# A change to a kernel

A Trainium2 kernel in Tile. Each change is traced through the code before it is run; then its result is given, and at the end why.

## The reference

~~~python
import math
import jax, jax.numpy as jnp
from jax import lax
import numpy as np
D_MODEL = 1024
BATCH = 1
SEQ = 1024
DEPTH = 1
S5_WIDTH = D_MODEL // 2
S5_GROUP = 16
S5_GROUPS = S5_WIDTH // S5_GROUP
S5_STATE = 64
ATTN_HEADS = 8
HEAD_DIM = 64
ATTN_WIDTH = ATTN_HEADS * HEAD_DIM
Q_BLOCK = 128
FFN_HIDDEN = int(math.ceil(8 * D_MODEL / 3 / 256)) * 256
N_ADA = 6
RMS_EPS = 1e-6
IN_SIZES = (S5_WIDTH, ATTN_WIDTH, ATTN_WIDTH, ATTN_WIDTH, D_MODEL, D_MODEL)
IN_SPLITS = tuple(int(s) for s in np.cumsum(IN_SIZES)[:-1])
IN_WIDTH = int(sum(IN_SIZES))
kernel_name = "hybrid_s5_stickbreaking_adaln_block"
def rmsnorm(x, g):
    xf = x.astype(jnp.float32)
    xf = xf * lax.rsqrt(jnp.mean(xf * xf, axis=-1, keepdims=True) + RMS_EPS)
    return (xf * g.astype(jnp.float32)).astype(x.dtype)
def modulate(h, shift, scale):
    return h * (1.0 + scale) + shift
def _linear_recurrence(e1, e2):
    a1, b1 = e1
    a2, b2 = e2
    return a2 * a1, a2 * b1 + b2
def s5_branch(u, lam_re, lam_im, log_dt, b_re, b_im, c_re, c_im, d_skip, w_glu, b_glu):
    bsz, seq, _ = u.shape
    uf = u.astype(jnp.float32).reshape(bsz, seq, S5_GROUPS, S5_GROUP)
    lam = lax.complex(lam_re.astype(jnp.float32), lam_im.astype(jnp.float32))
    dt = jnp.exp(log_dt.astype(jnp.float32))[:, None]
    lam_bar = jnp.exp(lam * dt)
    b = lax.complex(b_re.astype(jnp.float32), b_im.astype(jnp.float32))
    b_bar = ((lam_bar - 1.0) / lam)[..., None] * b
    bu = jnp.einsum('btgi,gpi->btgp', uf.astype(jnp.complex64), b_bar)
    a = jnp.broadcast_to(lam_bar, bu.shape)
    _, states = lax.associative_scan(_linear_recurrence, (a, bu), axis=1)
    cmat = lax.complex(c_re.astype(jnp.float32), c_im.astype(jnp.float32))
    y = jnp.einsum('btgp,gip->btgi', states, cmat).real + d_skip.astype(jnp.float32) * uf
    y = jax.nn.gelu(y.reshape(bsz, seq, S5_WIDTH))
    y = y * jax.nn.sigmoid(y @ w_glu.astype(jnp.float32) + b_glu.astype(jnp.float32))
    return y.astype(u.dtype)
def stick_breaking_attention(q, k, v):
    bsz, seq, _ = q.shape
    n_blocks = seq // Q_BLOCK
    scale = 1.0 / math.sqrt(HEAD_DIM)
    qh = q.astype(jnp.float32).reshape(bsz, n_blocks, Q_BLOCK, ATTN_HEADS, HEAD_DIM)
    qh = qh.transpose(1, 0, 3, 2, 4)
    kh = k.astype(jnp.float32).reshape(bsz, seq, ATTN_HEADS, HEAD_DIM).transpose(0, 2, 1, 3)
    vh = v.astype(jnp.float32).reshape(bsz, seq, ATTN_HEADS, HEAD_DIM).transpose(0, 2, 1, 3)
    starts = jnp.arange(n_blocks, dtype=jnp.int32) * Q_BLOCK
    key_pos = jnp.arange(seq, dtype=jnp.int32)[None, :]
    def one_block(args):
        qb, t0 = args
        z = jnp.einsum('bhqd,bhkd->bhqk', qb, kh) * scale
        q_pos = t0 + jnp.arange(Q_BLOCK, dtype=jnp.int32)[:, None]
        mask = key_pos < q_pos
        log_not = jnp.where(mask, jax.nn.log_sigmoid(-z), 0.0)
        suffix = lax.cumsum(log_not, axis=3, reverse=True) - log_not
        weights = jnp.where(mask, jnp.exp(jax.nn.log_sigmoid(z) + suffix), 0.0)
        return jnp.einsum('bhqk,bhkd->bhqd', weights, vh)
    out = lax.map(one_block, (qh, starts))
    out = out.transpose(1, 0, 3, 2, 4).reshape(bsz, seq, ATTN_WIDTH)
    return out.astype(q.dtype)
def setup_inputs(seed: int = 0) -> dict:
    key = jax.random.key(seed)
    ks = jax.random.split(key, 26)
    f32 = jnp.float32
    D, L, G, P, GS = D_MODEL, DEPTH, S5_GROUPS, S5_STATE, S5_GROUP
    def nrm(k, shape, s):
        return jax.random.normal(k, shape, f32) * s
    return {
        "x": nrm(ks[0], (BATCH, SEQ, D), 1.0),
        "c": nrm(ks[1], (BATCH, D), 1.0),
        "w_ada": nrm(ks[2], (L, D, N_ADA * D), 0.1 * D ** -0.5),
        "b_ada": nrm(ks[3], (L, N_ADA * D), 0.1),
        "norm1_g": 1.0 + nrm(ks[4], (L, D), 0.01),
        "w_in": nrm(ks[5], (L, D, IN_WIDTH), D ** -0.5),
        "lam_re": -0.5 + nrm(ks[6], (L, G, P), 0.01),
        "lam_im": jnp.pi * jnp.arange(P, dtype=f32)[None, None, :] + nrm(ks[7], (L, G, P), 0.01),
        "log_dt": jax.random.uniform(ks[8], (L, G), f32, math.log(1e-3), math.log(1e-1)),
        "b_re": nrm(ks[9], (L, G, P, GS), (2.0 * GS) ** -0.5),
        "b_im": nrm(ks[10], (L, G, P, GS), (2.0 * GS) ** -0.5),
        "c_re": nrm(ks[11], (L, G, GS, P), (2.0 * P) ** -0.5),
        "c_im": nrm(ks[12], (L, G, GS, P), (2.0 * P) ** -0.5),
        "d_skip": nrm(ks[13], (L, G, GS), 1.0),
        "w_glu": nrm(ks[14], (L, S5_WIDTH, S5_WIDTH), S5_WIDTH ** -0.5),
        "b_glu": nrm(ks[15], (L, S5_WIDTH), 0.02),
        "w_a": nrm(ks[16], (L, S5_WIDTH, D), S5_WIDTH ** -0.5),
        "w_b": nrm(ks[17], (L, ATTN_WIDTH, D), ATTN_WIDTH ** -0.5),
        "w_o": nrm(ks[18], (L, D, D), D ** -0.5),
        "norm2_g": 1.0 + nrm(ks[19], (L, D), 0.01),
        "w_ffn_gate": nrm(ks[20], (L, D, FFN_HIDDEN), D ** -0.5),
        "w_ffn_up": nrm(ks[21], (L, D, FFN_HIDDEN), D ** -0.5),
        "w_ffn_down": nrm(ks[22], (L, FFN_HIDDEN, D), FFN_HIDDEN ** -0.5),
        "norm_f_g": 1.0 + nrm(ks[23], (D,), 0.01),
    }
def reference(x, c, w_ada, b_ada, norm1_g, w_in, lam_re, lam_im, log_dt, b_re, b_im, c_re, c_im,
              d_skip, w_glu, b_glu, w_a, w_b, w_o, norm2_g, w_ffn_gate, w_ffn_up, w_ffn_down, norm_f_g):
    cond = jax.nn.silu(c)
    for l in range(DEPTH):
        mod = (cond @ w_ada[l] + b_ada[l])[:, None, :]
        sh1, sc1, g1, sh2, sc2, g2 = jnp.split(mod, N_ADA, axis=-1)
        h = modulate(rmsnorm(x, norm1_g[l]), sh1, sc1)
        proj = h @ w_in[l]
        u, q, k, v, gate_a, gate_b = jnp.split(proj, IN_SPLITS, axis=-1)
        y_a = s5_branch(u, lam_re[l], lam_im[l], log_dt[l], b_re[l], b_im[l], c_re[l], c_im[l],
                        d_skip[l], w_glu[l], b_glu[l]) @ w_a[l]
        y_b = stick_breaking_attention(q, k, v) @ w_b[l]
        merged = (jax.nn.sigmoid(gate_a) * y_a + jax.nn.sigmoid(gate_b) * y_b) @ w_o[l]
        x = x + g1 * merged
        h = modulate(rmsnorm(x, norm2_g[l]), sh2, sc2)
        ffn = (jax.nn.silu(h @ w_ffn_gate[l]) * (h @ w_ffn_up[l])) @ w_ffn_down[l]
        x = x + g2 * ffn
    return rmsnorm(x, norm_f_g)
_drawn_inputs = setup_inputs
def setup_inputs(seed=0):
    import zlib
    import numpy as np
    out = dict(_drawn_inputs(seed))
    spreads = {}
    factors = {'norm1_g': 8.0,
     'lam_re': 64.0,
     'lam_im': 64.0,
     'log_dt': 64.0,
     'b_re': 64.0,
     'b_im': 64.0,
     'c_re': 64.0,
     'c_im': 64.0,
     'd_skip': 2.8,
     'w_glu': 8.0,
     'b_glu': 64.0,
     'norm2_g': 32.291,
     'norm_f_g': 32.829}
    for name, (base, spread) in spreads.items():
        noise = np.random.default_rng([zlib.crc32(name.encode()), seed]).standard_normal(out[name].shape)
        drawn = base * np.exp(spread * noise) if base else spread * noise
        out[name] = __import__('jax').numpy.asarray(drawn.astype(out[name].dtype))
    for name, factor in factors.items():
        out[name] = (out[name] * factor).astype(out[name].dtype)
    return out
~~~

## The kernel

This version passes the check below. Parts that the changes do not touch are left out, as marked.

~~~python
import math
from contextlib import ExitStack
import concourse.bass as bass
import concourse.tile as tile
from concourse import mybir
from concourse._compat import with_exitstack
from concourse.masks import make_identity
F32 = mybir.dt.float32
F32R = mybir.dt.float32r
I32 = mybir.dt.int32
AF = mybir.ActivationFunctionType
ALU = mybir.AluOpType
PSUM = bass.MemoryType.PSUM
# ... lines 14 to 22 left out
class S5:
    def __init__(self, tc, pool, work, psum, ident, lam_reT, lam_imT, log_dtT, b_re, b_im, c_re, c_im, d_skip):
        self.tc, self.nc = tc, tc.nc
        self.pool, self.work, self.psum, self.ident = pool, work, psum, ident
        self.params(lam_reT, lam_imT, log_dtT, b_re, b_im, c_re, c_im, d_skip)
    def small(self, name):
        return self.pool.tile([128, 16], F32, name=name)
# ... lines 30 to 59 left out
    def params(self, lre, lim, ldt, b_re, b_im, c_re, c_im, d_skip):
# ... lines 61 to 67 left out
        dt, ar, th, n, r = (tmp() for _ in range(5))
# ... lines 69 to 172 left out
        ps = self.psum.tile([128, 512], F32, name="s5a")
        nc.tensor.transpose(ps[0:16, 0:32], dsk, self.ident[0:32, 0:32])
        nc.vector.tensor_copy(self.dT, ps[0:16, 0:32])
    def tables(self, m):
# ... lines 177 to 180 left out
        tc_ = work.tile([128, 4, 128], F32, name="tc", bufs=2)
        tn = work.tile([128, 4, 128], F32, name="tn", bufs=2)
        p1 = work.tile([128, 4, 64], F32, name="p1", bufs=1)
        p2 = work.tile([128, 4, 64], F32, name="p2", bufs=1)
# ... lines 185 to 198 left out
        for n in (1, 2, 4):
            src, dst = slice(8 - n, 8), slice(8 - 2 * n, 8 - n)
            sh = [128, 4, n, 16]
            self.cmul(gp, er[:, :, dst], ei[:, :, dst], er[:, :, src], ei[:, :, src],
# ... lines 203 to 206 left out
        for k, e in ((0, er), (1, ei)):
            ps = self.psum.tile([128, 512], F32, name="s5a")
            for r in range(4):
                nc.tensor.transpose(ps[:, 128 * r:128 * r + 128], e[:, r].rearrange("p j i -> p (j i)"), self.ident)
            nc.scalar.copy(inj[:, k].rearrange("p r q -> p (r q)"), ps)
# ... lines 212 to 224 left out
        rt = work.tile([16, 8, 128], F32, name="rt", bufs=1)
        bst = self.bst.rearrange("p r g i -> p (r g) i")
        for h in range(2):
            ps = self.psum.tile([128, 512], F32, name="s5a")
# ... lines 229 to 232 left out
            nc.scalar.copy(rt[:, 4 * h:4 * h + 4].rearrange("p g q -> p (g q)"), ps[0:16])
        dd = work.tile([16, 8, 16], F32, name="dd", bufs=1)
# ... lines 235 to 237 left out
        v.tensor_tensor(rt[:, :, 0:16], rt[:, :, 0:16], dd, ALU.add)
        tz = work.tile([128, 8, 128], F32, name="tz")
        gp.memset(tz, 0.0)
        for j in range(8):
            eng = nc.sync if j % 2 else nc.scalar
            eng.dma_start(out=tz[16 * j:16 * j + 16, :, 16 * j:128], in_=rt[:, :, 0:128 - 16 * j])
        return tc_, tn, inj, o, tz
    def run(self, m, tabs, u_src, y_dst):
# ... lines 246 to 252 left out
        ps = []
        for k in range(2):
            p = self.psum.tile([128, 4, 128], F32, name=f"s5s{k}", bufs=1)
# ... lines 256 to 259 left out
            ps.append(p)
# ... lines 261 to 270 left out
        tt(gi, m1, m2, ALU.subtract)
# ... lines 272 to 284 left out
        self.last = gp(m4[:, :, a], gr[:, :, a], tn[:, :, a], ALU.mult)
        for g in range(2):
            q = slice(64 * g, 64 * g + 64)
            tt(h[0:64, :, g, b], m1[q, :, a], m2[q, :, a], ALU.subtract)
            tt(h[64:128, :, g, b], m3[q, :, a], m4[q, :, a], ALU.add)
        y = work.tile([128, 8, 128], F32, name="y")
        for hf in range(2):
            p = self.psum.tile([128, 512], F32, name="s5a")
            for q in range(4):
                g = 4 * hf + q
                pq = p[:, 128 * q:128 * q + 128]
                self.last_mm = nc.tensor.matmul(pq, lhsT=tz[:, g], rhs=u[:, g], start=True, stop=False)
                nc.tensor.matmul(pq, lhsT=o[:, g, 1:9].rearrange("p e i -> p (e i)"), rhs=h[:, g // 2, g % 2],
                                 start=False, stop=True)
            nc.scalar.copy(y[:, 4 * hf:4 * hf + 4].rearrange("p g c -> p (g c)"), p)
        for j in range(8):
            eng = nc.sync if j % 2 else nc.scalar
            eng.dma_start(out=y_dst.rearrange("(g i) j c -> j i g c", i=16)[j], in_=y[16 * j:16 * j + 16])
# ... lines 303 to 308 stand in the diff
WEB, WRB, OSB, ZDVE, SPOOL, HD = (2, 2, 2, (), (0, 1, 2, 3, 4, 5, 6, 7), (0, 4))
PINS = (0, 10, 24, 32, 40, 48, 55, 60)
PRODUCTS = ((0, 0), (0, 1), (1, 0))
class Turns:
    def __init__(self, *pools):
        self.pools, self.n = pools, 0
    def tile(self, shape, dtype, name):
        self.n += 1
        pool, tag = self.pools[self.n % len(self.pools)]
        return pool.tile(shape, dtype, name=tag)
class Block:
    def __init__(self, tc, ins, out):
        self.tc, self.nc = tc, tc.nc
        self.i, self.out = ins, out
        self.turn = self.turn2 = self.turn3 = self.turn4 = 0
    def pool(self, name, bufs=1, space=None, side="left"):
        if space is None:
            return self.tc.tile_pool(name=name, bufs=bufs, side=side)
        return self.tc.tile_pool(name=name, bufs=bufs, space=space)
    def weight(self, src, scale=None, lo_eng=None, hi_eng=None, first=None, ring=None):
        nc = self.nc
        if ring is None:
            ring = self.wring[self.turn % len(self.wring)]
            self.turn += 1
        pool, tag = ring
        if tag == "wx":
            st = self.wring[0][0].tile([P, 1024], F32, name="ws", bufs=2)
        else:
            st = pool.tile([P, 1024], F32, name=tag + "s", bufs=2 if tag == "w" else 1)
        h = pool.tile([P, 1024], F32R, name=tag + "h")
        l = pool.tile([P, 1024], F32R, name=tag + "l")
        ld = nc.sync.dma_start(out=st.rearrange("p (a b) -> p a b", b=src.shape[-1]) if len(src.shape) == 3 else st, in_=src)
        if first is not None:
            self.after(ld, first)
        if scale is not None:
            sv = st.rearrange("p (a b) -> p a b", b=src.shape[-1]) if len(src.shape) == 3 else st
            nc.gpsimd.tensor_tensor(sv, sv, scale, ALU.mult)
        if hi_eng is None:
            nc.scalar.copy(h, st)
        else:
            hi_eng.tensor_scalar(h, st, 1.0, 0.0, ALU.mult, ALU.add)
        (lo_eng or nc.vector).tensor_tensor(l, st, h.bitcast(F32), ALU.subtract)
        return h, l
    def rstd(self, pool, ss, n):
# ... lines 353 to 356 left out
        nc.vector.tensor_scalar(v, ss, 1.0 / 1024.0, 1e-6, ALU.mult, ALU.add)
        self.after(nc.scalar.activation(y, v, AF.Ln), self.fence)
        nc.scalar.activation(y, y, AF.Exp, scale=-0.5)
# ... lines 360 to 363 left out
        return y
    def after(self, ins, first):
        self.tc.add_manual_dep(ins.ins, first.ins.name, mybir.DependencyInfo(mybir.DependencyClass.NoSync, mybir.DependencyReason.DATA),
                               reason="order")
    def exp_ln(self, first=None):
        ins = self.tc.keep_in_program_order(self.nc.scalar.preload_act_table_set("natural_log_exp_and_others"))
        if first is not None:
            self.after(ins, first)
# ... lines 372 to 377 stand in the diff
        nc.gpsimd.memset(mask, 0.0)
        nc.gpsimd.affine_select(out=mask, in_=mask, compare_op=ALU.is_gt, fill=MASKED, base=0,
# ... lines 380 to 402 stand in the diff
        x_v = i["x"].rearrange("o (t p) d -> p (o t) d", p=P)
# ... lines 404 to 456 stand in the diff
        n = kts * 3
        j = 0
        for k in range(kts):
            for a, b in PRODUCTS:
                self.nc.tensor.matmul(ps, lhsT=w[a][:, k], rhs=act[h][:, b, k], start=(j == 0), stop=(j == n - 1))
# ... lines 462 to 482 stand in the diff
                for k in range(KT):
                    for a, b in PRODUCTS:
                        nc.tensor.matmul(ps[:, 0:256], lhsT=self.hT[t // 4][:, a, k, P * (t % 4):P * (t % 4) + P],
                                         rhs=ws[k // 4][b][:, k % 4], start=(j == 0), stop=(j == 23))
# ... lines 487 to 493 stand in the diff
        nc = self.nc
        w = self.w3(self.weight(self.in_cols(2048 + 1024 * g + P * m), first=first, ring=ring, hi_eng=(HG & 1) and g and nc.gpsimd or None, lo_eng=(HG & 2) and g and nc.gpsimd or None))
        for h in range(2):
            ps = (mm or self.mm).tile([P, 512], F32, name="mm")
            self.project(ps, w, h, self.hT)
            st = gp.tile([P, 512], F32, name="gst")
            if h:
                nc.vector.tensor_copy(st, ps)
            else:
                nc.scalar.copy(st, ps)
            nc.sync.dma_start(out=self.gD[g, P * m:P * m + P, 512 * h:512 * h + 512], in_=st)
    def qk_proj(self, hp, qp, kp, first):
        nc = self.nc
        q = [qp.tile([P, 1024], F32R, name="q") for _ in range(2)]
        k = [kp.tile([P, 2, 1024], F32R, name="k") for _ in range(2)]
        A, B = slice(0, 64), slice(64, 128)
        wq = self.w3(self.weight(self.in_cols(512 + P * hp), first=first, lo_eng=nc.gpsimd, hi_eng=HQ and nc.gpsimd, ring=self.wring[0]))
        for h in range(2):
            ps = self.mm.tile([P, 512], F32, name="mm")
            self.project(ps, wq, h, self.hT)
            s = slice(512 * h, 512 * h + 512)
            for t, a, b in ((q[0], A, B), (q[1], B, A)):
                nc.scalar.activation(t[a, s], ps[a], AF.Copy, scale=0.125)
                nc.vector.scalar_tensor_tensor(t[b, s], ps[a], 0.125, t[a, s].bitcast(F32), ALU.mult, ALU.subtract)
        wk = self.w3(self.weight(self.in_cols(1024 + P * hp), first=first, lo_eng=nc.gpsimd, hi_eng=HQ and nc.gpsimd, ring=self.wring[0]))
        for h in range(2):
            ps = self.mm.tile([P, 512], F32, name="mm")
            self.project(ps, wk, h, self.hT)
            s = slice(512 * h, 512 * h + 512)
            nc.scalar.copy(k[0][:, 0, s], ps)
            nc.vector.tensor_tensor(k[0][:, 1, s], ps, k[0][:, 0, s].bitcast(F32), ALU.subtract)
            for t, a, b in ((k[1], A, B), (k[1], B, B), (k[0], B, A)):
                nc.sync.dma_start(out=t[a, :, s].bitcast(F32), in_=k[0][b, :, s].bitcast(F32))
        return q, k
    def scores(self, q, k, i, work):
# ... lines 529 to 531 left out
        for c in reversed(range(0, n, 512)):
# ... lines 533 to 536 left out
            a = work.tile([P, 512], F32, name="wa", bufs=8)[:, 0:e - c]
            s = work.tile([P, 512], F32, name="we", bufs=WEB)[:, 0:e - c]
            r = work.tile([P, 512], F32, name="wr", bufs=WRB)[:, 0:e - c]
# ... lines 540 to 543 left out
            if f:
# ... lines 545 to 547 left out
                else:
                    nc.scalar.copy(a[:, 0:f], z[:, 0:f])
            nc.vector.tensor_scalar(s.bitcast(I32), a.bitcast(I32), 0x7FFFFFFF, None, ALU.bitwise_and)
            nc.vector.tensor_scalar(r, a, 0.0, None, ALU.max)
            nc.scalar.activation(s, s, AF.Exp, scale=-1.0)
            nc.scalar.activation(s, s, AF.Ln, bias=1.0)
# ... lines 554 to 556 left out
            (nc.gpsimd if self.turn3 % 8 in SPOOL else nc.vector).tensor_tensor(a, a, r, ALU.subtract)
# ... lines 558 to 560 left out
    def head(self, hd, q, k, V, work, wt, keep=None):
        nc = self.nc
        for I in range(4):
            w = []
            for j in range(2):
                w.append(self.scores(q, k, 2 * I + j, work))
                self.marks.append(self.z_mm)
            av = self.avp.tile([P, 512], F32, name="av")[:, 0:256]
            nk = 2 * I + 2
            for kb in range(0, nk, 2):
                ps = self.wtp.tile([P, 2, 2, P], F32, name="wtp")
                last = kb + 2 == nk
                for d in range(2):
                    c = P * ((kb + d) % 4)
                    for j in range(2):
                        if last and d == 1 and j == 0:
# ... lines 577 to 580 left out
                parts = [(0, slice(0, 2)), (1, slice(1, 2))] if last else [(slice(0, 2), slice(0, 2))]
                self.turn4 += 1
                for d, j in parts:
                    if self.turn4 % 8 in HD:
                        nc.vector.tensor_copy(h[:, d, j], ps[:, d, j])
                    else:
                        nc.scalar.copy(h[:, d, j], ps[:, d, j])
                    nc.vector.tensor_tensor(l[:, d, j], ps[:, d, j], h[:, d, j].bitcast(F32), ALU.subtract)
                order = [(0, h), (1, h), (1, l), (0, l)] if last else [(0, h), (0, l), (1, h), (1, l)]
                for n, (d, x) in enumerate(order):
                    j = slice(1, 2) if last and d else slice(0, 2)
                    nc.tensor.matmul(av[:, P * j.start:256], lhsT=V[:, kb + d, hd % 2], rhs=x[:, d, j].rearrange("p j q -> p (j q)"),
                                     start=(kb == 0 and n == 0), stop=(last and n == 3))
# ... lines 594 to 596 left out
            os = work.tile([P, 2, 256], F32, name="os", bufs=OSB)[b]
            o = os[:, 1]
            nc.scalar.copy(o, av[a])
            nc.vector.tensor_tensor(o, av[b], o, ALU.add)
            if keep is None:
                hi, lo = os[:, 0].bitcast(F32R), o.bitcast(F32R)
            else:
                hi, lo = (keep[b, t, 256 * I:256 * I + 256] for t in range(2))
            nc.gpsimd.tensor_scalar(hi, o, 1.0, 0.0, ALU.mult, ALU.add)
            nc.gpsimd.tensor_tensor(lo, o, hi.bitcast(F32), ALU.subtract)
            if keep is None:
                nc.sync.dma_start(out=self.oD[64 * hd:64 * hd + 64, :, 256 * I:256 * I + 256], in_=os)
# ... lines 609 to 623 stand in the diff
        c = 2048 + 512 * n
        t = tp.tile([P, 1024], F32, name=tags[0])
        nc.sync.dma_start(out=t.rearrange("p (a b) -> p a b", a=2), in_=self.aD[:, n:n + 2])
        nc.sync.dma_start(out=row, in_=self.i["b_ada"][0, c:c + 1024].partition_broadcast(P))
        for j in range(2):
            js = slice(512 * j, 512 * j + 512)
            ps = pp.tile([P, 512], F32, name=tags[1])
            nc.tensor.matmul(ps, lhsT=self.ones, rhs=t[:, js], start=True, stop=True)
            nc.vector.tensor_tensor(row[:, js], ps, row[:, js], ALU.add)
    def ada_cols(self, const, tp, pp):
        nc = self.nc
        ps = pp.tile([P, 512], F32, name="pa")
        for a in range(2):
            t = tp.tile([P, 1024], F32, name="ac")
            nc.sync.dma_start(out=t.rearrange("p (a b) -> p a b", a=2), in_=self.aD[:, 2 + 2 * a:4 + 2 * a])
            for k in range(KT):
                nc.tensor.matmul(ps[:, 8 * a + k:8 * a + k + 1], lhsT=t[:, P * k:P * k + P], rhs=self.ones[:, 0:1], start=True, stop=True)
        self.mod2 = const.tile([P, 16], F32, name="mod2")
        self.G2 = const.tile([P, KT], F32, name="G2")
        nc.vector.tensor_tensor(self.mod2, ps[:, 0:16], self.cols[:, 88:104], ALU.add)
        nc.vector.scalar_tensor_tensor(self.G2, self.mod2[:, 8:16], 1.0, self.cols[:, 56:64], ALU.add, ALU.mult)
    def split(self, hi, lo, src, eng=None):
        self.nc.scalar.copy(hi, src)
        (eng or self.nc.vector).tensor_tensor(lo, src, hi.bitcast(F32), ALU.subtract)
    def glu(self, yp_, y2p, tp):
# ... lines 649 to 651 left out
        for m in range(4):
            yv = y[:, m].rearrange("p (c j) -> p j c", j=8)
            for j in (0, 4):
                raw = yp_.tile([P, 4, P], F32, name="raw", bufs=2)
# ... lines 656 to 659 left out
        src = i["w_glu"][0].rearrange("(k p) n -> p k n", p=P)
        for c in range(2):
            w = self.w3(self.weight(src[:, :, 256 * c:256 * c + 256]), 256)
            for m in (2 * c, 2 * c + 1):
                wm = [t[:, :, P * (m % 2):P * (m % 2) + P] for t in w]
                for h in range(2):
                    s = slice(512 * h, 512 * h + 512)
                    ps = self.mm.tile([P, 512], F32, name="mm")
                    self.project(ps, wm, h, self.halves(yp), 4)
                    sg = tp.tile([P, 512], F32, name="sg", bufs=3)
                    self.sig = nc.scalar.activation(sg, ps, AF.Sigmoid, bias=self.cols[:, 112 + m:113 + m])
# ... lines 671 to 674 left out
    def branch_a(self, y2p, tp):
        nc, i = self.nc, self.i
        src = i["w_a"][0].rearrange("(k p) n -> p k n", p=P)
        for c in range(4):
            w = self.w3(self.weight(src[:, :, 256 * c:256 * c + 256]), 256)
            for m in (2 * c, 2 * c + 1):
                for h in range(2):
                    s = slice(512 * h, 512 * h + 512)
                    gt = tp.tile([P, 512], F32, name="sg", bufs=3)
                    nc.sync.dma_start(out=gt, in_=self.gD[0, P * m:P * m + P, s])
                    self.after(nc.scalar.activation(gt, gt, AF.Sigmoid), self.sig)
                    ps = self.mm.tile([P, 512], F32, name="mm")
# ... lines 687 to 689 left out
    def branch_b(self, ops, const, tp, pa, g1):
        nc, i = self.nc, self.i
        mg = [self.PA.tile([P, 2, KT, 512], F32R, name="pa"), self.PB.tile([P, 2, KT, 512], F32R, name="pb")]
        src = i["w_b"][0].rearrange("(k p) n -> p k n", p=P)
        ws = [self.w3(self.weight(src[:, :, 0:256]), 256)]
        for c in range(4):
            if c == 1:
                self.ada_row(g1, 0, tp, pa, ("ac", "pa"))
            if c == 2:
                self.ada_cols(const, tp, pa)
            if c < 3:
                ws.append(self.w3(self.weight(src[:, :, 256 * c + 256:256 * c + 512]), 256))
            w = ws[c]
            for m in (2 * c, 2 * c + 1):
                wm = [t[:, :, P * (m % 2):P * (m % 2) + P] for t in w]
                for h in range(2):
                    s = slice(512 * h, 512 * h + 512)
                    gt = tp.tile([P, 512], F32, name="gb", bufs=6)
                    nc.sync.dma_start(out=gt, in_=self.gD[1, P * m:P * m + P, s])
                    ma = tp.tile([P, 512], F32, name="ma", bufs=6)
                    nc.sync.dma_start(out=ma, in_=self.nD[P * m:P * m + P, s])
                    self.after(nc.scalar.activation(gt, gt, AF.Sigmoid), self.last_exp)
# ... lines 712 to 721 left out
    def attend_out(self, mg, x1, g1, const, tp, pp, tpp):
        nc, i = self.nc, self.i
        mod, G = self.mod2, self.G2
        x_v = i["x"].rearrange("o (t p) d -> p (o t) d", p=P)
        src = i["w_o"][0].rearrange("(k p) n -> p k n", p=P)
        h2, xhs = [], []
        for c in range(2):
            cs = slice(512 * c, 512 * c + 512)
            gc = g1[:, cs].unsqueeze(1).broadcast_to([P, 2, 512])
            ws = [self.w3(self.weight(src[:, 2 * a:2 * a + 2, cs], scale=gc), 512) for a in range(4)]
            for t in range(KT if c == 0 else 0):
                nc.sync.dma_start(out=x1[:, t], in_=x_v[:, t])
            for t in range(KT):
                ps = pp.tile([P, 512], F32, name="wo")
                j = 0
                for k in range(KT):
                    for a, b in PRODUCTS:
                        nc.tensor.matmul(ps, lhsT=mg[t // 4][:, a, k, P * (t % 4):P * (t % 4) + P], rhs=ws[k // 2][b][:, k % 2],
# ... lines 740 to 744 left out
                if t % 4 == 0:
                    h2.append((self.PC, self.PA)[t // 4].tile([P, 2, KT, 512], F32R, name="pa"))
                xh = tp.tile([P, 1024], F32, name="xh", bufs=XHB)
                xhs.append(xh)
                ss = const.tile([P, 1], F32, name="ss2", bufs=2)
                nc.scalar.activation(xh, x1[:, t], AF.Square, accum_out=ss)
                r = self.rstd(const, ss, 1)
                nc.scalar.mul(xh, x1[:, t], r)
                if t % 2 == 0:
                    continue
                for k in range(0, KT, 2):
# ... lines 756 to 760 left out
                    for kk in range(2):
                        hi, lo = (h2[-1][:, j, k + kk, s] for j in range(2))
                        G_, m_ = G[:, k + kk:k + kk + 1], mod[:, k + kk:k + kk + 1]
                        if kk < HFN:
                            f = tp.tile([P, 256], F32, name="hf", bufs=HFB)
                            nc.vector.tensor_scalar(f, q[:, kk], G_, m_, ALU.mult, ALU.add)
                            nc.scalar.activation(hi, q[:, kk], AF.Identity, bias=m_, scale=G_)
                            nc.gpsimd.tensor_tensor(lo, f, hi.bitcast(F32), ALU.subtract)
                        else:
                            nc.vector.tensor_scalar(q[:, kk], q[:, kk], G_, m_, ALU.mult, ALU.add)
                            nc.scalar.copy(hi, q[:, kk])
                            nc.vector.tensor_tensor(lo, q[:, kk], hi.bitcast(F32), ALU.subtract)
        return h2
    def ffn(self, h2, x1, const, hp, tp, gp, dp):
        nc, i = self.nc, self.i
        g2 = self.rp.tile([P, 1024], F32, name="row")
        self.ada_row(g2, 6, tp, dp, ("ft", "dn"))
        gf = tp.tile([P, 1024], F32, name="gf", bufs=1)
# ... lines 779 to 782 left out
        def gate_up(ch):
            hid = hp.tile([P, 2, 2, 1024], F32R, name="hid")
            for j in range(2):
                m = 2 * ch + j
                ms = slice(P * m, P * m + P)
                a = self.w3(self.weight(wg[:, :, ms]))
                b = self.w3(self.weight(wu[:, :, ms]))
                for h in range(2):
# ... lines 791 to 795 left out
                    t = tp.tile([P, 1024], F32, name="ft")[:, 0:512]
                    self.silu = nc.scalar.activation(t, pg, AF.Silu)
# ... lines 798 to 800 left out
        def down(chs, hids):
            ws = [(hid, j, self.weight(wd[2 * ch + j], scale=g2)) for ch, hid in zip(chs, hids) for j in range(2)]
            for t in range(KT):
                ts = slice(P * t, P * t + P)
                for c in range(2):
# ... lines 806 to 808 left out
                    for hid, j, w in ws:
                        for a, b in PRODUCTS:
                            nc.tensor.matmul(ps, lhsT=hid[:, a, j, ts], rhs=w[b][:, cs], start=(n == 0), stop=(n == 3 * len(ws) - 1))
                            n += 1
                    nc.vector.tensor_tensor(x1[:, t, cs], ps, x1[:, t, cs], ALU.add)
                if chs[-1] == NC - 1:
                    if t == 0:
                        self.exp_ln(self.silu)
                    o = tp.tile([P, 1024], F32, name="ft")
                    ss = const.tile([P, 1], F32, name="ss3", bufs=2)
                    nc.scalar.activation(o, x1[:, t], AF.Square, accum_out=ss)
                    r = self.rstd(const, ss, 1)
# ... lines 821 to 823 left out
        for ch in range(NC):
            hids.append(gate_up(ch))
# ... lines 826 to 828 left out
    def run(self):
        tc, nc, i = self.tc, self.nc, self.i
        with ExitStack() as es:
            dram = es.enter_context(tc.tile_pool(name="dram", bufs=1, space=bass.MemoryType.DRAM))
# ... lines 833 to 839 left out
            const = es.enter_context(self.pool("const"))
# ... lines 841 to 845 left out
            self.PB = pb.enter_context(self.pool("pb"))
            with ExitStack() as s1:
                mm = s1.enter_context(self.pool("mm", 1, PSUM))
                mg_ = s1.enter_context(self.pool("mg", 1, PSUM))
                self.mm = Turns((mm, "mm"), (mg_, "mm"))
                self.consts(const)
                gps = ExitStack()
                gp = gps.enter_context(self.pool("g", 2, side="right"))
# ... lines 854 to 878 stand in the diff
                            self.pool("wtp", 2, PSUM) as self.wtp, self.pool("avp", 1, PSUM) as self.avp:
                        self.marks = []
                        self.mm = mm
                        ops = [None] * 4
                        for hp in range(4):
# ... lines 884 to 890 stand in the diff
                                ops[3] = (keep[:, 0], keep[:, 1])
                            for a in range(2):
                                self.head(2 * hp + a, q[a], k[a], V, work, wt, keep if hp == 3 else None)
                                if hp == 3 and a == 0:
                                    for m in range(3):
                                        if m < 2:
                                            t = kp.tile([P, 2, 1024], F32R, name="k")
                                            ops[m] = (t[:, 0], t[:, 1])
                                        else:
                                            ops[m] = tuple(qp.tile([P, 1024], F32R, name="q") for _ in range(2))
                                        for j in range(2):
                                            ld = nc.sync.dma_start(out=ops[m][j].bitcast(F32), in_=self.oD[P * m:P * m + P, j])
                                            self.after(ld, self.marks[-4])
                        for m in range(KT):
                            self.gate(1, m, gp, self.marks[PINS[m]] if m else None, (wg, "wg"), mg_)
                    gps.close()
                    self.rp = es.enter_context(self.pool("row", 1, side="right"))
                    g1 = self.rp.tile([P, 1024], F32, name="row")
                    tp = s3.enter_context(self.pool("mt", 2))
                    pa = s3.enter_context(self.pool("pa", 6, PSUM))
                    mg = self.branch_b(ops, const, tp, pa, g1)
            with ExitStack() as s4:
                xp = s4.enter_context(self.pool("x1", 1, side="right"))
                x1 = xp.tile([P, KT, 1024], F32, name="x1")
                self.PC = s4.enter_context(self.pool("pc", 1, side="right"))
                wx = s4.enter_context(self.pool("wx", WXB, side="right"))
                self.wring = [(wp, "w"), (wp, "w"), (wg, "wg"), (wx, "wx"), (wx, "wx"), (wx, "wx")][:3 + WXB]
                self.turn = 0
                self.exp_ln()
                gup = s4.enter_context(self.pool("gu", GUB, PSUM))
                with self.pool("ot", 2, side="right") as tp, self.pool("wop", WOB, PSUM) as pp, self.pool("tq", TQB, PSUM) as tpp:
                    h2 = self.attend_out(mg, x1, g1, const, tp, pp, tpp)
                pb.close()
                hp = s4.enter_context(self.pool("hid", 2))
                tp = s4.enter_context(self.pool("ft", 2, side="right"))
                dp = s4.enter_context(self.pool("dn", 8 - GUB, PSUM))
                self.ffn(h2, x1, const, hp, tp, gup, dp)
def hybrid_block(tc, args, out):
    Block(tc, args, out).run()
_INS = ["x", "c", "w_ada", "b_ada", "norm1_g", "w_in", "lam_re", "lam_im", "log_dt", "b_re", "b_im", "c_re", "c_im",
        "d_skip", "w_glu", "b_glu", "w_a", "w_b", "w_o", "norm2_g", "w_ffn_gate", "w_ffn_up", "w_ffn_down", "norm_f_g"]
_OUTS = [((1, 1024, 1024), "float32")]
def kernel(**inputs):
# ... lines 934 to 945 left out
    for k, (shape, dtype) in enumerate(_OUTS):
        dt = _mybir.dt.from_np(_np.dtype(dtype))
        outs.append(nc.dram_tensor(f"out_{k}_dram", shape, dt, kind="ExternalOutput").ap())
# ... lines 949 to 953 left out
~~~

## The check

Each version is built for the chip and then run in the instruction-level simulator with its race detector on. The run must end, and the outputs must be finite and agree with the reference within bounds. A version can fail by a data race, a semaphore race, a deadlock, NaN or inf, wrong values, a read of memory that it has not written, or a refusal by the build. The simulator fills memory that was never written with NaN and refuses most reads of bytes that still belong to an earlier tile. Tile gives a tile its slot at its first write; tiles of one tag take their slots in the order in which the code first writes them, while other ready work may be reordered; a deadlock over slots is found when the kernel is built. The race detector takes semaphore waits and drains, with what follows from them, as order. Queue order serves between TensorE's matmuls and transposes, except in the row-tile case below; on another engine it does not order a compute instruction's write after an earlier compute instruction's read, whatever the distance. It also counts as data races, when nothing orders them, two engines on one PSUM bank and 32-partition quadrant, reads included; two matmuls from different row tiles of one tiling mode into one bank and quadrant; and two Pool instructions in which different Q7 cores both read or both write the same 16 partitions, the cores being counted from each operand's start partition. A wait on an engine's compute instruction covers its earlier compute instructions. Most reads of SBUF or PSUM bytes last written under another tensor's name are refused, padding included.

## Change 1, to the kernel above

~~~diff
--- before.py
+++ after.py
@@ -303,6 +303,10 @@
 P = 128
 KT = 8
 MASKED = -1.0e30
+AK, AP = (2, -2)
+GAB = 4
+QPIN = -16
+TPB, XH1, WAB = (2, 2, 3)
 XHB, HFN, HFB = (4, 1, 2)
 WXB, GUB, WOB, TQB = (2, 3, 2, 3)
 HQ, HG = (None, 3)
@@ -372,6 +376,10 @@
         self.fence = ins
     def consts(self, const):
         nc, i = self.nc, self.i
+        self.cond = const.tile([P, KT], F32, name="cond")
+        nc.sync.dma_start(out=self.cond, in_=i["c"].rearrange("o (p k) -> (o p) k", k=KT))
+        nc.scalar.activation(self.cond, self.cond, AF.Silu)
+        self.exp_ln()
         self.ident = const.tile([P, P], F32, name="ident")
         make_identity(nc, self.ident)
         mask = self.mask = const.tile([P, P], F32, name="mask")
@@ -380,23 +388,21 @@
                                 pattern=[[-1, P]], channel_multiplier=1)
         self.ones = const.tile([P, P], F32, name="ones")
         nc.vector.memset(self.ones, 1.0)
+    def small(self, const, pp):
+        nc, i = self.nc, self.i
         rows = const.tile([P, P], F32, name="rows")
         ld = const.tile([16, 2], F32, name="ld")
         nc.gpsimd.memset(rows, 0.0)
-        nc.scalar.dma_start(out=ld, in_=i["log_dt"].rearrange("o (a b) -> (o a) b", b=2))
+        for a, n, k in ((64, "b_ada", 48), (48, "norm1_g", 8), (56, "norm2_g", 8), (112, "b_glu", 4)):
+            nc.sync.dma_start(out=rows[a:a + k], in_=i[n].rearrange("o (k p) -> (o k) p", p=P))
+        nc.sync.dma_start(out=ld, in_=i["log_dt"].rearrange("o (a b) -> (o a) b", b=2))
         nc.vector.tensor_copy(rows[0:16].rearrange("p (a b) -> p a b", a=2), ld.unsqueeze(2).broadcast_to([16, 2, 64]))
-        nc.scalar.dma_start(out=rows[16:32], in_=i["lam_re"].rearrange("o (a b) p -> (o a) (b p)", b=2))
-        nc.scalar.dma_start(out=rows[32:48], in_=i["lam_im"].rearrange("o (a b) p -> (o a) (b p)", b=2))
-        for a, n, k in ((48, "norm1_g", 8), (56, "norm2_g", 8), (64, "b_ada", 48), (112, "b_glu", 4)):
-            nc.scalar.dma_start(out=rows[a:a + k], in_=i[n].rearrange("o (k p) -> (o k) p", p=P))
+        nc.sync.dma_start(out=rows[16:32], in_=i["lam_re"].rearrange("o (a b) p -> (o a) (b p)", b=2))
+        nc.sync.dma_start(out=rows[32:48], in_=i["lam_im"].rearrange("o (a b) p -> (o a) (b p)", b=2))
         self.cols = const.tile([P, P], F32, name="cols")
-        ps = self.mm.tile([P, 512], F32, name="mm")
+        ps = pp.tile([P, 512], F32, name="tp")
         nc.tensor.transpose(ps[:, 0:P], rows, self.ident)
         nc.vector.tensor_copy(self.cols, ps[:, 0:P])
-        self.cond = const.tile([P, KT], F32, name="cond")
-        nc.scalar.dma_start(out=self.cond, in_=i["c"].rearrange("o (p k) -> (o p) k", k=KT))
-        nc.scalar.activation(self.cond, self.cond, AF.Silu)
-        self.exp_ln()
     def start(self, const, up):
         nc, i = self.nc, self.i
         ss = const.tile([P, KT], F32, name="ss1")
@@ -404,53 +410,72 @@
         w_v = i["w_ada"].rearrange("o (p k) (s n) -> (o p) k s n", k=KT, n=1024)
         self.hT = [self.PA.tile([P, 2, KT, 512], F32R, name="pa"), self.PB.tile([P, 2, KT, 512], F32R, name="pb")]
         with self.pool("s0", 1, side="right") as sp, self.pool("s0a", 2, side="right") as ap, \
-                self.pool("s0p", 1, PSUM) as pp, self.pool("s0t", 1, PSUM) as tp, self.pool("s0m", 4, PSUM) as mp:
+                self.pool("s0p", 1, PSUM) as pp, self.pool("s0t", TPB, PSUM) as tp, self.pool("s0m", 5 - TPB, PSUM) as mp:
             x = sp.tile([P, KT, 1024], F32, name="x")
             xT = sp.tile([P, KT, 1024], F32, name="xT")
-            for t in range(KT):
-                nc.sync.dma_start(out=x[:, t], in_=x_v[:, t])
             ps = pp.tile([P, 2, KT], F32, name="adap")
             mod = const.tile([P, 2, KT], F32, name="mod1")
             G = const.tile([P, KT], F32, name="G1")
-            ws = []
-            for t in range(KT):
-                nc.scalar.activation(xT[:, t], x[:, t], AF.Square, accum_out=ss[:, t:t + 1])
-            for h in range(2):
+            ws, chain = [], []
+            def half(h):
                 r = self.rstd(const, ss[:, 4 * h:4 * h + 4], 4)
                 for t in range(4):
-                    xt = x[:, 4 * h + t]
-                    if t % 2:
-                        nc.gpsimd.tensor_scalar(xt, xt, r[:, t:t + 1], 0.0, ALU.mult, ALU.add)
+                    xt, rt = x[:, 4 * h + t], r[:, t:t + 1]
+                    if t == 0:
+                        nc.scalar.mul(xt, xt, rt)
+                    elif t == 1:
+                        nc.gpsimd.tensor_scalar(xt, xt, rt, 0.0, ALU.mult, ALU.add)
                     else:
-                        nc.scalar.mul(xt, xt, r[:, t:t + 1])
+                        nc.vector.tensor_scalar(xt, xt, rt, None, ALU.mult)
                 for k in range(KT):
                     q = tp.tile([P, 512], F32, name="tp")
                     for t in range(4):
                         nc.tensor.transpose(q[:, P * t:P * t + P], x[:, 4 * h + t, P * k:P * k + P], self.ident)
                     nc.scalar.copy(xT[:, k, 512 * h:512 * h + 512], q)
-            for k in range(KT):
-                w = ap.tile([P, KT, 2, P], F32, name="wa")
+            def load(h):
+                for t in range(4 * h, 4 * h + 4):
+                    nc.sync.dma_start(out=x[:, t], in_=x_v[:, t])
+                    sq = xT[:, 2 * (t % 4):2 * (t % 4) + 2, 512:1024]
+                    nc.scalar.activation(sq, x[:, t].rearrange("p (a b) -> p a b", a=2), AF.Square, accum_out=ss[:, t:t + 1])
+            def ada(k):
+                w = ap.tile([P, KT, 2, P], F32, name="wa", bufs=WAB)
                 for q in range(2):
-                    nc.sync.dma_start(out=w[:, :, q], in_=w_v[:, :, q, P * k:P * k + P])
+                    self.last_ada = nc.sync.dma_start(out=w[:, :, q], in_=w_v[:, :, q, P * k:P * k + P])
                 if k < 3:
                     ws.append(self.u_weight(k))
                 acc = ap.tile([P, 2, P], F32, name="acc")
-                nc.vector.tensor_scalar(acc, w[:, 0], self.cond[:, 0:1], None, ALU.mult)
+                ins = nc.vector.tensor_scalar(acc, w[:, 0], self.cond[:, 0:1], None, ALU.mult)
+                if chain:
+                    self.after(ins, chain[-1])
                 for j in range(1, KT):
-                    nc.vector.scalar_tensor_tensor(acc, w[:, j], self.cond[:, j:j + 1], acc, ALU.mult, ALU.add)
+                    ins = nc.vector.scalar_tensor_tensor(acc, w[:, j], self.cond[:, j:j + 1], acc, ALU.mult, ALU.add)
+                chain.append(ins)
                 for q in range(2):
                     nc.tensor.matmul(ps[:, q, k:k + 1], lhsT=acc[:, q], rhs=self.ones[:, 0:1], start=True, stop=True)
                 b = self.cols[:, 64:80].rearrange("p (q k) -> p q k", q=2)
                 nc.vector.tensor_tensor(mod[:, :, k], ps[:, :, k], b[:, :, k], ALU.add)
                 nc.vector.scalar_tensor_tensor(G[:, k:k + 1], mod[:, 1, k:k + 1], 1.0, self.cols[:, 48 + k:49 + k], ALU.add, ALU.mult)
-                for h in range(2):
-                    t = self.hT[h]
-                    xk = xT[:, k, 512 * h:512 * h + 512]
-                    nc.scalar.activation(t[:, 0, k], xk, AF.Identity, bias=mod[:, 0, k:k + 1], scale=G[:, k:k + 1])
-                    nc.vector.tensor_scalar(xk, xk, G[:, k:k + 1], mod[:, 0, k:k + 1], ALU.mult, ALU.add)
-                    nc.gpsimd.tensor_tensor(t[:, 1, k], xk, t[:, 0, k].bitcast(F32), ALU.subtract)
+            def modulate(k, h):
+                t = self.hT[h]
+                xk = xT[:, k, 512 * h:512 * h + 512]
+                nc.scalar.activation(t[:, 0, k], xk, AF.Identity, bias=mod[:, 0, k:k + 1], scale=G[:, k:k + 1])
+                nc.vector.tensor_scalar(xk, xk, G[:, k:k + 1], mod[:, 0, k:k + 1], ALU.mult, ALU.add)
+                nc.gpsimd.tensor_tensor(t[:, 1, k], xk, t[:, 0, k].bitcast(F32), ALU.subtract)
+            load(0)
+            self.small(const, tp)
+            half(0)
+            for k in range(KT):
+                ada(k)
+                modulate(k, 0)
+                if k == XH1:
+                    load(1)
+                    half(1)
+                    for j in range(XH1):
+                        modulate(j, 1)
+                if k >= XH1:
+                    modulate(k, 1)
             for m in range(4):
-                self.u_proj(m, ws[m] if m < 3 else self.u_weight(m), [self.mm, mp, mp, self.mm][m], up)
+                self.u_proj(m, ws[m] if m < 3 else self.u_weight(m, self.last_ada), ((self.mm, self.mm), (mp, mp), (mp, mp), (self.mm, self.mm))[m], up)
     def in_cols(self, c0):
         return self.i["w_in"][0].rearrange("(k p) n -> p k n", p=P)[:, :, c0:c0 + P]
     def project(self, ps, w, h, act, kts=KT):
@@ -462,21 +487,22 @@
                 j += 1
     def w3(self, w, n=P):
         return [t.rearrange("p (k n) -> p k n", n=n) for t in w]
-    def u_weight(self, m):
-        return self.w3(self.weight(self.in_cols(P * m)))
-    def u_proj(self, m, w, pp, sp):
+    def u_weight(self, m, first=None):
+        return self.w3(self.weight(self.in_cols(P * m), first=first, lo_eng=self.nc.gpsimd))
+    def u_proj(self, m, w, pps, sp):
         nc = self.nc
         us = sp.tile([P, 8, P], F32, name="us")
         for h in range(2):
-            ps = pp.tile([P, 512], F32, name="mm")
+            ps = pps[h].tile([P, 512], F32, name="mm")
             self.project(ps, w, h, self.hT)
-            nc.scalar.copy(us[:, :, 64 * h:64 * h + 64], ps.rearrange("p (c j) -> p j c", j=8))
+            self.upin = nc.scalar.copy(us[:, :, 64 * h:64 * h + 64], ps.rearrange("p (c j) -> p j c", j=8))
         nc.sync.dma_start(out=self.uD[P * m:P * m + P], in_=us)
     def v_proj(self, vp):
+        self.vpins = []
         nc = self.nc
         src = self.i["w_in"][0].rearrange("(k p) n -> p k n", p=P)
         for c in range(2):
-            ws = [self.w3(self.weight(src[:, 4 * a:4 * a + 4, 1536 + 256 * c:1792 + 256 * c]), 256) for a in range(2)]
+            ws = [self.w3(self.weight(src[:, 4 * a:4 * a + 4, 1536 + 256 * c:1792 + 256 * c], first=self.last_ada), 256) for a in range(2)]
             for t in range(KT):
                 ps = self.mm.tile([P, 512], F32, name="mm")
                 j = 0
@@ -487,7 +513,7 @@
                         j += 1
                 pv = ps[:, 0:256].rearrange("p (h d) -> p h d", d=64)
                 v = vp.tile([P, 4, P], F32R, name="vst")
-                nc.scalar.copy(v[:, :, 0:64], pv)
+                self.vpins.append(nc.scalar.copy(v[:, :, 0:64], pv))
                 nc.vector.tensor_tensor(v[:, :, 64:128], pv, v[:, :, 0:64].bitcast(F32), ALU.subtract)
                 nc.sync.dma_start(out=self.vD[P * t:P * t + P, 4 * c:4 * c + 4], in_=v.bitcast(F32))
     def gate(self, g, m, gp, first=None, ring=None, mm=None):
@@ -609,15 +635,17 @@
     def ada_rest(self, ap, first):
         nc, i = self.nc, self.i
         w_v = i["w_ada"].rearrange("o (p k) n -> (o p) k n", k=KT)
-        for n in (4, 5, 6, 7, 8, 9, 10, 11):
-            acc = ap.tile([P, 512], F32, name="acc", bufs=1)
-            for k in range(KT):
-                w = ap.tile([P, 512], F32, name="aw", bufs=2)
-                self.after(nc.sync.dma_start(out=w, in_=w_v[:, k, 512 * n:512 * n + 512]), first)
-                if k == 0:
-                    nc.vector.tensor_scalar(acc, w, self.cond[:, k:k + 1], None, ALU.mult)
-                else:
-                    nc.vector.scalar_tensor_tensor(acc, w, self.cond[:, k:k + 1], acc, ALU.mult, ALU.add)
+        for n in range(4, 12):
+            acc = ap.tile([P, 512], F32, name="acc", bufs=2)
+            for k in range(0, KT, AK):
+                w = ap.tile([P, AK, 512], F32, name="aw", bufs=2)
+                self.after(nc.sync.dma_start(out=w, in_=w_v[:, k:k + AK, 512 * n:512 * n + 512]), first)
+                for j in range(AK):
+                    cj = self.cond[:, k + j:k + j + 1]
+                    if k + j == 0:
+                        nc.vector.tensor_scalar(acc, w[:, j], cj, None, ALU.mult)
+                    else:
+                        nc.vector.scalar_tensor_tensor(acc, w[:, j], cj, acc, ALU.mult, ALU.add)
             nc.sync.dma_start(out=self.aD[:, n - 4], in_=acc)
     def ada_row(self, row, n, tp, pp, tags):
         nc = self.nc
@@ -854,25 +882,30 @@
                 with self.pool("us", 2, side="right") as up:
                     self.start(const, up)
                     with self.pool("s5", 1, side="right") as pool, self.pool("s5w", 1, side="right") as work, \
-                            self.pool("vs", 2, side="right") as vp, self.pool("s5p", 2, PSUM) as psum:
+                            self.pool("vs", 2, side="right") as vp, self.pool("ar", 1, side="right") as ap, self.pool("s5p", 2, PSUM) as psum:
                         s5 = S5(tc, pool, work, psum, self.ident, self.cols[:, 16:32], self.cols[:, 32:48], self.cols[:, 0:16],
                                 *(i[n] for n in ("b_re", "b_im", "c_re", "c_im", "d_skip")))
+                        lasts = []
                         for m in range(4):
                             s5.run(m, s5.tables(m), self.uD[P * m:P * m + P], self.yD[P * m:P * m + P])
+                            lasts.append(s5.last)
                         self.v_proj(vp)
                         for m in range(KT):
                             self.gate(0, m, gp, s5.last_mm if m >= 6 else None)
+                        self.ada_rest(ap, lasts[AP] if 4 > AP >= 0 else self.last_ada if AP == -1 else self.upin if AP == -2 else self.vpins[AP - 4])
                 with ExitStack() as s3:
-                    with self.pool("ar", 1, side="right") as ap, self.pool("ta", 2, side="right") as tp, \
-                            self.pool("y2", 1, side="right") as y2:
+                    with self.pool("ta", 2, side="right") as tp, \
+                            self.pool("y2", 1, side="right") as y2, self.pool("ga", GAB, PSUM) as ga, self.pool("qx", 6 - GAB, PSUM) as qx:
                         y2p = y2.tile([P, 2, 4, 1024], F32R, name="y2p")
+                        self.mm = Turns((ga, "ga"))
                         with self.pool("y", 1, side="right") as yp:
                             self.glu(yp, y2p, tp)
                         kp = s3.enter_context(self.pool("k", 4))
                         qp = s3.enter_context(self.pool("q", 4))
+                        self.mm = Turns((mm, "mm"), *[(qx, "qx")] * (6 - GAB))
                         qk = [self.qk_proj(0, qp, kp, None)]
+                        self.mm = Turns((ga, "ga"))
                         self.branch_a(y2p, tp)
-                        self.ada_rest(ap, s5.last)
                     self.exp_ln()
                     vp = s3.enter_context(self.pool("v", 2))
                     with self.pool("work", 1) as work, self.pool("wt", 2) as wt, self.pool("zp", 3, PSUM) as self.zp, \
@@ -884,7 +917,7 @@
                             V = vp.tile([P, KT, 2, P], F32R, name="V")
                             nc.sync.dma_start(out=V.bitcast(F32), in_=self.vD.rearrange("(t p) h d -> p t h d", p=P)[:, :, 2 * hp:2 * hp + 2])
                             if hp:
-                                qk.append(self.qk_proj(hp, qp, kp, self.marks[-16]))
+                                qk.append(self.qk_proj(hp, qp, kp, self.marks[QPIN]))
                             q, k = qk[hp]
                             if hp == 3:
                                 keep = vp.tile([P, 2, 1024], F32R, name="V")
~~~

### Trace

**Step 1. The diff, hunk by hunk.**
- Constants: `AK, AP = (2, -2)`, `GAB = 4`, `QPIN = -16`, `TPB, XH1, WAB = (2, 2, 3)`.
- `consts`: the `cond` load, its Silu and `exp_ln()` move to the top; the `cond` DMA goes to sync.
- New method `small(const, pp)`: `rows`, `ld` and `cols`, with loads on sync and the transpose into tag "tp".
- `start`: s0t gets 2 banks and s0m gets 3; `x` is loaded in halves; squares go to scratch in `xT`; `wa` has 3 buffers; `chain` edges appear; modulation is split by half.
- `u_weight`/`u_proj`: residual on gpsimd, optional `first`, one pool per half, `self.upin`.
- `v_proj`: `first=self.last_ada`, `vpins`.
- `ada_rest`: two k rows per DMA, `aw` [P,2,512], `acc` bufs 2.
- `run`: pool "ar" moves to the S5 phase, as does the call; pools `ga` and `qx` in PSUM; `self.mm` is reassigned; `QPIN` names -16.

**Step 2. Is `cols` written before each read?** `consts` no longer makes it. `start` calls `self.small(const, tp)` after `load(0)` and before `half(0)` and every `ada(k)`. The first reader is `b = self.cols[:, 64:80]` in `ada(0)`. S5 takes its slices after `start` returns. Rows 0:16 come from `ld`, 16:32 and 32:48 from lam, 48:56, 56:64, 64:112 and 112:116 from the loop, and 116:128 from `gp` memset zero. `self.ident` is made in `consts`. The transpose reads all 128 rows, all of them written.

**Step 3. Do the Silu and the fence still stand?** `self.cond` is loaded, passed through Silu, then `self.exp_ln()` sets `self.fence`. The first `rstd` call, which needs `self.fence`, is in `half(0)`, later. `cond` is first read by `tensor_scalar(acc, w[:, 0], self.cond[:, 0:1]...)`. It is defined by then.

**Step 4. PSUM in `start`.** mm 1 + mg 1 + s0p 1 + s0t 2 + s0m 3 = 8 banks. `[P, 512]` F32 is 2048 bytes, one bank. For m=0, `pps` is `(self.mm, self.mm)`, so `Turns` alternates mm and mg; m=1 and m=2 use `mp`, tag "mm", 3 slots; m=3 returns to the turns. `adap` is one bank of single-column matmuls with start and stop both set. A `first_mm` clears bits and not data, as the Trainium skill's PSUM page says, so earlier columns keep their values.

**Step 5. Does the square scratch in `xT` damage data?** `sq = xT[:, 2*(t%4):2*(t%4)+2, 512:1024]` has shape [128,2,512]; the input view of `x[:, t]` has the same shape. For t=0 it covers k 0,1; for t=3 it covers k 6,7; t=4 covers k 0,1 again. `half(0)` writes columns 0:512 only, and `modulate(k, 0)` reads 0:512 only. At k=2, `load(1)` squares tiles 4..7, then `half(1)` overwrites 512:1024 for all eight k, and `modulate(0, 1)` reads afterwards. No transposed value sits in the second half before `half(1)`, so the scratch loses nothing. `accum_out` is [P,1] over a two-dimensional free pattern; the skill says that the accumulator adds along the free dim, and 1024 results per partition give the same sum.

**Step 6. Does each k and half get modulated once, after `mod` and `G`?** k=0: `ada(0)`, `modulate(0,0)`. k=1: the same. k=2: `ada(2)`, `modulate(2,0)`, then `load(1)`, `half(1)`, `modulate(0,1)`, `modulate(1,1)`, `modulate(2,1)`. k=7: both halves. The sixteen blocks of `hT` are all written. `modulate` rewrites `xk` on vector after the scalar read; Tile tracks the write-after-read.

**Step 7. `half`'s operands.** t=0 is on scalar, t=1 on gpsimd, t=2 and 3 on vector with `rt` a [P,1] pointer and `None` second scalar. All are in SBUF and start at partition 0. The in-place vector form has identical input and output addresses, so the partial-overlap hazard does not arise. `r` from `half(0)` is last read before `half(1)` asks for another, in program order, so a single slot would not cycle.

**Step 8. Slots and edges.** `wa` with 3 slots and `acc` with 2 are written and consumed in k order. `chain[-1]` is an earlier vector instruction, so the edge points backwards. `u_weight(3, self.last_ada)` and the `v_proj` loads are ordered by a NoSync edge behind a sync DMA issued earlier in the code. For AP = -2 the expression in `run` gives `self.upin`, the last scalar copy in `u_proj`, set inside `start`. None of these points forward, so no edge closes a cycle. `ws` is appended for k 0, 1, 2, and m=3 takes a fresh one.

**Step 9. `lo_eng=self.nc.gpsimd` in `u_weight`.** It subtracts `h.bitcast(F32)` from `st` into `l`, all in SBUF and spanning partitions 0–127, so each Q7 core touches its own 16 partitions. No PSUM operand is involved.

**Step 10. `ada_rest`, by hand.** For n=4, k=0: `w` is [128,2,512] from `w_v[:, 0:2, 2048:2560]`; j=0 starts `acc`, j=1 accumulates with `cond[:, 1:2]`. A middle trip, k=4, uses columns 4 and 5. The last trip, k=6, uses 6 and 7. n=11 writes `aD[:, 7]`. The readers, `ada_row(g1, 0, ...)`, `ada_cols` and `ada_row(g2, 6, ...)`, come later and cover 0:2, 2:6 and 6:8. Its new place is after the gates, before the "ar" pool closes.

**Step 11. PSUM in s3.** mm 1 + mg 1 + ga 4 + qx 2 = 8. `Turns((ga, "ga"))` maps name "mm" to "ga"; the q/k turns are mm, qx, qx. Could ga or qx still hold banks at attention? Their `with` ends before `self.pool("zp", 3, PSUM)`; then zp 3 + wtp 2 + avp 1 + mm + mg = 8. `self.mm = mm` is reset there. `kp` and `qp` open on the left side, while `ta` and `y2` are on the right, so those SBUF stacks still close in order.

**Step 12. S5 phase.** PSUM is s5a 2 + s5s0 + s5s1 + mm + mg = 6. `self.mm` is still the mm/mg turns for `v_proj` and `gate`. `ar` adds `aw` 2×4096 + `acc` 2×2048 = 12 KiB of SBUF there.

**Step 13. SBUF in `start`.** Growth is one `wa`, 8192 bytes. Printed parts: x and xT 64 KiB, hT 64, wa 24, acc 2, us 8, gst 4, about 166 KiB. The depths of `wp` and `wg` are in left-out lines, so neither this total nor the S5 one can be formed. Nothing printed shows an overflow.

**Step 14. Weighing.** No race, forward edge or unwritten read appears. The riskiest new access is the scratch square in `xT[..., 512:1024]`; `nc.scalar.copy(xT[:, k, 512 * h:512 * h + 512], q)` in `half(1)` closes it by overwriting before `modulate(j, 1)`. The residual doubt is space in the start and S5 phases. The forecast is a pass.

Verdict before the run: it passes the check (chance of passing: 84 in 100).

### Result

The version passed the check.

## Why change 1 passed

A near version gave wrong values:

~~~text
output 0 (1, 1024, 1024): relative error 8.396e-01 (under 2e-2 is asked for); farthest at (0, 479, 903): -279.6685791015625 for 129.14230346679688
~~~

From that version to this one:

~~~diff
--- before.py
+++ after.py
@@ -436,5 +436,6 @@
                 for t in range(4 * h, 4 * h + 4):
                     nc.sync.dma_start(out=x[:, t], in_=x_v[:, t])
-                    nc.scalar.activation(xT[:, t], x[:, t], AF.Square, accum_out=ss[:, t:t + 1])
+                    sq = xT[:, 2 * (t % 4):2 * (t % 4) + 2, 512:1024]
+                    nc.scalar.activation(sq, x[:, t].rearrange("p (a b) -> p a b", a=2), AF.Square, accum_out=ss[:, t:t + 1])
             def ada(k):
                 w = ap.tile([P, KT, 2, P], F32, name="wa", bufs=WAB)
~~~

The easiest place to break was the scratch of the squares. `load(1)` runs at `k == XH1`, that is k=2, when `half(0)` has already filled `xT[:, k, 0:512]` for all eight k and only k 0 to 2 have been through `modulate(k, 0)`.

The near version squared tile t into `xT[:, t]`, all 1024 columns. For t=4 to 7 that overwrote columns 0:512 of blocks 4 to 7 before `modulate(4, 0)` to `modulate(7, 0)` read them. Half of the channels of `hT[0]` were then built from squared x, finite and ordered, so the run gave only wrong values: relative error 8.396e-01. The farthest point, token 479, lies in half 0, as expected.

Here `sq = xT[:, 2 * (t % 4):2 * (t % 4) + 2, 512:1024]` keeps the scratch in columns that hold nothing until `half(1)` overwrites them for every k, ahead of `modulate(j, 1)`. The four tiles of a load use block pairs 0-1, 2-3, 4-5 and 6-7.

The kernel before the change also squared into `xT[:, t]`; there all eight squares were written in the code before the `for h in range(2)` loop put the first transpose into `xT`.

The deciding rule is one of order: Tile keeps conflicting accesses to the same bytes in the order in which the code writes them, and cannot know that an overwritten value was still wanted.

The trace in hindsight. The forecast was right. Step 5 decided it: it ran the scratch blocks for t=0, 3 and 4, and noted that `half(0)` fills only columns 0:512 while no transposed value sits in 512:1024 before `half(1)`. Step 6 gave the order at k=2 that makes the point matter.



The pass settles the doubt about space left in steps 13 and 14, whose totals depended on left-out pool depths, and the slot of `r` in step 7, whose allocation is in left-out lines. The chip itself was not run.

To carry over. When a loop that used a later result's buffer as scratch is split and its second part moves after the first results are written, list which columns hold values still to be read at that moment and check that the scratch misses them.
